# A change to a kernel

A Trainium2 kernel in Tile for eight cores. Each change is traced through the code before it is run; then its result is given, and at the end why.

## The inputs

From the reference program:

~~~python
D_MODEL = 1024
BATCH = 1
SEQ = 1024
DEPTH = 2
GRID_W = 64
CTX_LEN = 256
EPS = 1e-6
DN_HEADS = 4
DN_DK = 128
DN_DV = 128
DN_CHUNK = 64
DN_CONV_W = 3
QK_W = DN_HEADS * DN_DK
V_W = DN_HEADS * DN_DV
QKV_W = 2 * QK_W + V_W
POOL_WINDOWS = (2, 4, 8, 16)
POOL_GROUP = D_MODEL // 8
POOL_WIDTH = len(POOL_WINDOWS) * POOL_GROUP
MIX_WIDTH = V_W + POOL_WIDTH
EVEN_IN = QKV_W + V_W + 4 * DN_HEADS + POOL_WIDTH
SC_CONV_W = 3
N_EXPERTS = 16
D_EXPERT = D_MODEL // 2
EC_CAPACITY_FACTOR = 2
N_EVEN = (DEPTH + 1) // 2
N_ODD = DEPTH // 2
kernel_name = "hybrid_dit_deltanet_pool_shortconv_ecmoe"
_drawn_inputs = setup_float32
def setup_float32(seed: int = 0) -> dict:
    key = jax.random.key(0)
    ks = jax.random.split(key, 24)
    f32 = jnp.float32
    D = D_MODEL
    nrm = lambda k, shape, s: jax.random.normal(k, shape, f32) * s
    dt = jnp.exp(jax.random.uniform(ks[10], (N_EVEN, 2, DN_HEADS), f32, math.log(1e-3), math.log(1e-1)))
    return {
        "x": nrm(ks[0], (BATCH, SEQ, D), 1.0),
        "c": nrm(ks[1], (BATCH, D), 1.0),
        "ctx": nrm(ks[2], (BATCH, CTX_LEN, D), 1.0),
        "c_ctx": nrm(ks[3], (D,), 1.0),
        "ada_w": nrm(ks[4], (DEPTH, D, 6 * D), 0.5 * D ** -0.5),
        "ada_b": nrm(ks[5], (DEPTH, 6 * D), 0.02),
        "norm_mix": 1.0 + nrm(ks[6], (DEPTH, D), 0.02),
        "norm_ffn": 1.0 + nrm(ks[7], (DEPTH, D), 0.02),
        "norm_final": 1.0 + nrm(ks[8], (D,), 0.02),
        "ev_w_in": nrm(ks[9], (N_EVEN, D, EVEN_IN), D ** -0.5),
        "dn_conv": nrm(ks[11], (N_EVEN, DN_CONV_W, QKV_W), DN_CONV_W ** -0.5),
        "dn_a_log": jnp.log(jax.random.uniform(ks[12], (N_EVEN, 2, DN_HEADS), f32, 1.0, 16.0)),
        "dn_dt_bias": dt + jnp.log(-jnp.expm1(-dt)),
        "dn_norm": 1.0 + nrm(ks[13], (N_EVEN, DN_DV), 0.02),
        "pool_w": nrm(ks[14], (N_EVEN, len(POOL_WINDOWS), POOL_GROUP, POOL_GROUP), POOL_GROUP ** -0.5),
        "pool_scale": 1.0 + nrm(ks[15], (N_EVEN, POOL_WIDTH), 0.1),
        "ev_w_out": nrm(ks[16], (N_EVEN, MIX_WIDTH, D), MIX_WIDTH ** -0.5),
        "sc_w_in": nrm(ks[17], (N_ODD, D, 3 * D), D ** -0.5),
        "sc_conv": nrm(ks[18], (N_ODD, SC_CONV_W, D), SC_CONV_W ** -0.5),
        "sc_w_out": nrm(ks[19], (N_ODD, D, D), D ** -0.5),
        "router": nrm(ks[20], (DEPTH, D, N_EXPERTS), D ** -0.5),
        "w_gate": nrm(ks[21], (DEPTH, N_EXPERTS, D, D_EXPERT), D ** -0.5),
        "w_up": nrm(ks[22], (DEPTH, N_EXPERTS, D, D_EXPERT), D ** -0.5),
        "w_down": nrm(ks[23], (DEPTH, N_EXPERTS, D_EXPERT, D), D_EXPERT ** -0.5),
    }
def setup_float32(seed=0):
    import zlib
    import numpy as np
    out = dict(_drawn_inputs(seed))
    spreads = {}
    factors = {'ctx': 6.469,
     'c_ctx': 8.0,
     'norm_mix': 3.894,
     'norm_ffn': 6.113,
     'norm_final': 3.005,
     'dn_norm': 8.0}
    for name, (base, spread) in spreads.items():
        noise = np.random.default_rng([zlib.crc32(name.encode()), seed]).standard_normal(out[name].shape)
        drawn = base * np.exp(spread * noise) if base else spread * noise
        out[name] = __import__('jax').numpy.asarray(drawn.astype(out[name].dtype))
    for name, factor in factors.items():
        out[name] = (out[name] * factor).astype(out[name].dtype)
    return out
def setup_inputs():
    return {k: jnp.asarray(v).astype(jnp.bfloat16) for k, v in setup_float32(0).items()}
~~~

## The kernel

This version passes the check below. Parts that the changes do not touch are left out, as marked.

~~~python
from contextlib import ExitStack
import numpy as np
import concourse.bass as bass
from concourse import mybir
from concourse.libnrt import PhysicalAddress, get_dma_mask_from_physical, logical_to_physical_core_id
F32 = mybir.dt.float32
BF = mybir.dt.bfloat16
F16 = mybir.dt.float16
AF = mybir.ActivationFunctionType
ALU = mybir.AluOpType
AX = mybir.AxisListType
RG = [list(range(8))]
EPS = 1e-6
C8 = ("core_a", "core_b", "hbm")
def input_shard_spec():
    return {
        "ada_w": (None, C8, None),
        "c": (None, C8),
        "c_ctx": (C8,),
        "dn_a_log": (None, "hbm", ("core_a", "core_b")),
        "dn_dt_bias": (None, "hbm", ("core_a", "core_b")),
        "w_gate": (None, C8, None, None),
        "w_up": (None, C8, None, None),
        "w_down": (None, C8, None, None),
    }
def dbg(tc, name, ap):
    pass
# ... lines 28 to 53 left out
def kernel(tc, ins, outs):
    import ml_dtypes
    nc = tc.nc
    V, S, G, T, Y = nc.vector, nc.scalar, nc.gpsimd, nc.tensor, nc.sync
# ... lines 58 to 68 left out
    dr_s = S.partition_id() % 2
    def gather(dst, src, pat, kind="repeat"):
        with tc.collective(replica_groups=RG, shared_outs=[dst], sems=1) as cc:
            inc = cc.remote_dma_broadcast_einops(dst, src, remote_sem=cc.sems[0], **{kind: pat})
            cc.wait_inc(cc.sems[0], inc, acquire=[dst])
    def after(a, b):
        tc.add_manual_dep(a.ins, b.ins.name, mybir.DependencyInfo(mybir.DependencyClass.NoSync, mybir.DependencyReason.DATA), reason="order")
# ... lines 76 to 78 left out
    def ps(dt=F32, n=512):
        return psp.tile([128, n], dt, name="ps", tag="ps")
# ... lines 81 to 87 left out
    cc2 = pp.tile([128, 2], BF, name="cc2")
    Y.dma_start(out=cc2[:, 0:1], in_=ins["c"][0:1, :].rearrange("o p -> p o"))
    Y.dma_start(out=cc2[:, 1:2], in_=ins["c_ctx"][:].rearrange("(p o) -> p o", o=1))
    adaw = pj.tile([128, 6144], BF, name="adaw", tag="adaw")
    Y.dma_start(out=adaw[:, 0:2048], in_=ins["ada_w"][0, :, 0:2048])
    cst = pp.tile([128, 12 * 128], BF, name="cst")
    G.dma_start(out=cst[:], in_=c_b16[:, :])
    rowsA = pp.tile([128, 128], BF, name="rowsA")
# ... lines 96 to 98 left out
    wq = pj.tile([128, 8, 386], BF, name="wq")
    wi = ins["ev_w_in"][0].rearrange("(k p) c -> p k c", p=128)
    wg16 = pj.tile([128, 8, 16], BF, name="wg16")
    Y.dma_start(out=wg16[:], in_=wi[:, :, 2048:2064])
    perm = pp.tile([128, 128], BF, name="perm")
    Y.dma_start(out=perm[:], in_=c_perm[bass.ds(dr, 1), :, :].rearrange("o p c -> (o p) c"))
    xts = []
    def loadx(c):
        if c < 2:
            b = c + dr * (1 - 2 * c)
            src = ins["ctx"][0, bass.ds(b * 128, 128), :]
        else:
            b = (c - 2) + dr * (7 - 2 * (c - 2))
            src = ins["x"][0, bass.ds(b * 128, 128), :]
        xtc = pj.tile([128, 1024], BF, name="xt", tag="xt", bufs=6)
        xts.append(xtc)
        Y.dma_start(out=xtc[:], in_=src)
    for c in range(5):
        loadx(c)
    rowsB = pp.tile([38, 128], BF, name="rowsB")
# ... lines 119 to 127 left out
    ab = pp.tile([128, 2], BF, name="ab")
# ... lines 129 to 134 left out
    identf = pp.tile([128, 128], F32, name="identf")
    G.tensor_copy(identf[:], identb)
    ident16 = pp.tile([128, 128], F16, name="ident16")
    G.tensor_copy(ident16[:], identb)
    rev16 = pp.tile([128, 128], F16, name="rev16")
    G.tensor_copy(rev16[:], cst[:, 384:512])
    triuf = pp.tile([128, 128], F32, name="triuf")
    G.tensor_copy(triuf[:], cst[:, 128:256])
    permf = pp.tile([128, 128], F32, name="permf")
    G.tensor_copy(permf[:], perm[:])
    onesb = pp.tile([128, 128], BF, name="onesb")
    V.memset(onesb[:], 1.0)
    ones16 = pp.tile([128, 128], F16, name="ones16")
    V.memset(ones16[:], 1.0)
    onesf = pp.tile([128, 128], F32, name="onesf")
    V.memset(onesf[:], 1.0)
    nhalf = pp.tile([128, 16], F32, name="nhalf")
    V.memset(nhalf[:], -0.5)
    epsc = pp.tile([128, 1], F32, name="epsc")
    V.memset(epsc[:], EPS)
    phalf = pp.tile([128, 16], F32, name="phalf")
    V.memset(phalf[:], 0.5)
    iorf = pp.tile([128, 128], F32, name="iorf")
    G.iota(iorf[:], [[1, 128]], base=0, channel_multiplier=0, allow_small_or_imprecise_dtypes=True)
    tinyu = pp.tile([128, 128], F32, name="tinyu")
    G.tensor_scalar(tinyu[:], striub, 1e-37, 1.0, op0=ALU.mult, op1=ALU.mult)
    iorow = pp.tile([128, 128], F16, name="iorow")
    G.tensor_copy(iorow[:], iorf[:])
    def rsq(dst, src, scale):
        n = src.shape[1]
        t = pp.tile([128, 16], F32, name="rsqt", tag="rsqt", bufs=4)
        V.tensor_scalar(t[:, 0:n], src, scale, EPS, op0=ALU.mult, op1=ALU.add)
        G.tensor_tensor(out=dst, in0=t[:, 0:n], in1=nhalf[:, 0:n], op=ALU.pow)
    adA = pp.tile([128, 16, 2], F32, name="adA")
    adAr = pp.tile([128, 8, 32], F32, name="adAr")
    colA = pp.tile([128, 128], F32, name="colA")
    colB = pp.tile([128, 38], F32, name="colB")
    colB16 = pp.tile([128, 33], F16, name="colB16")
    colBb = pp.tile([128, 33], BF, name="colBb")
    mdA = pp.tile([128, 16, 2], F32, name="mdA")
    mixT = mp.tile([128, 8, 128], F16, name="mixT")
    sz = mp.tile([128, 512], F32, name="sz")
    QH = mp.tile([128, 1280], F16, name="QH")
    KH = mp.tile([128, 1280], F16, name="KH")
    VH = mp.tile([128, 1280], F16, name="VH")
    rstdx = mp.tile([128, 10], F32, name="rstdx")
    gatec = mp.tile([128, 10, 2], F32, name="gatec")
    DU = mp.tile([128, 10, 128], F32, name="DU")
    qdE = mp.tile([128, 10, 128], F16, name="qdE")
    h16 = mp.tile([128, 8, 128], F16, name="h16")
    wx = pj.tile([128, 8, 386], F16, name="wx")
    wc = pj.tile([128, 8, 386], F16, name="wc", tag="wc")
    bh = pj.tile([128, 8, 4], BF, name="bh")
    xT = pj.tile([128, 8, 1280], BF, name="xT")
    ssx = pj.tile([128, 10], F32, name="ssx")
    rb = pj.tile([128, 1280], F32, name="rb", tag="rb")
    rsh = pj.tile([128, 2, 10], BF, name="rsh")
    up = cv.tile([128, 3, 1284], F16, name="up")
    dg = cv.tile([128, 9, 128], F16, name="dg")
    bcv = cv.tile([128, 3, 2], F32, name="bcv")
    scd = pp.tile([128, 24, 128], BF, name="scd")
    sm = lambda nm: mp.tile([128, 10], F32, name=nm)
    v3 = lambda p, n: p[:, 0:128 * n].rearrange("p (c t) -> p c t", t=128)
    groups = [(0, 256, wc, 1), (256, 512, wx, 259), (768, 512, wx, 771)]
    csh = pp.tile([128, 4], BF, name="csh")
    def ada_part(w, j0, j1, dst, nv):
        p = ps()
        for j in range(j0, j1):
            T.matmul(p[:, 4 * (j - j0):4 * (j - j0) + 4], lhsT=w[:, 128 * j:128 * j + 128], rhs=csh[:], start=True, stop=True)
        n = j1 - j0
        m1 = pp.tile([128, 48, 4], F32, name="adam", tag="adam", bufs=2)
        V.tensor_copy(m1[:, 0:n, :], p[:, 0:4 * n].rearrange("p (a b) -> p a b", b=4))
        V.tensor_add(dst, m1[:, 0:n, 0:nv], m1[:, 0:n, 2:2 + nv])
    def AB(sc, sh, nrm, nm):
        a = pp.tile([128, 8], F32, name=nm + "a")
        V.scalar_tensor_tensor(a[:], sc, 1.0, nrm, op0=ALU.add, op1=ALU.mult)
        return a, sh
    def xsq(c):
        jk = pj.tile([128, 1024], BF, name="jk", tag="jk", bufs=1)
        S.activation(jk[:], xts[c][:], AF.Square, accum_out=ssx[:, c:c + 1])
    def xtr(c):
        p = ps(BF, 1024)
        for k in range(8):
            T.transpose(p[:, 128 * k:128 * k + 128], xts[c][:, 128 * k:128 * k + 128], perm[:])
        V.tensor_copy(xT[:, :, 128 * c:128 * c + 128], p[:].rearrange("p (k t) -> p k t", k=8))
    def rstds(c0, n):
        sl = slice(c0, c0 + n)
        rsq(rstdx[:, sl], ssx[:, sl], 1.0 / 1024)
        V.tensor_copy(rsh[:, 0, sl], rstdx[:, sl])
        V.tensor_sub(rsh[:, 1, sl], rstdx[:, sl], rsh[:, 0, sl])
    def rbrow(c0, n):
        p = ps()
        for c in range(n):
            for v in range(2):
                T.matmul(p[:, 128 * c:128 * c + 128], lhsT=rsh[:, v, c0 + c:c0 + c + 1].broadcast_to([128, 128]), rhs=perm[:], start=(v == 0), stop=(v == 1))
        S.copy(rb[:, 128 * c0:128 * (c0 + n)], p[:, 0:128 * n])
    pend = []
    def evac():
        for a in pend:
            V.tensor_mul(*a)
        pend.clear()
    def project(g, bs, now=True):
        (t0, n, w, u0) = groups[g]
        for b in bs:
            p = ps()
            for k in range(8):
                T.matmul(p[:, 0:n], lhsT=w[:, k, 128 * b:128 * b + 128], rhs=xT[:, k, t0:t0 + n], start=(k == 0), stop=(k == 7))
            pend.append((up[:, b, u0:u0 + n], p[:, 0:n], rb[:, t0:t0 + n]))
            if now:
                evac()
    rowp = {}
    def decayA(c0, n):
        p = rowp[c0] = ps()
        for i in range(n):
            T.matmul(p[:, 128 * i:128 * i + 128], lhsT=ld[:, c0 + i:c0 + i + 1].broadcast_to([128, 128]), rhs=triuf[:], start=(i == 0), stop=(i == n - 1), skip_group_check=True)
        if c0:
            S.activation(qdE[:, c0:c0 + n, :], v3(p, n), AF.Exp)
    def decayB(c0, n):
        p = rowp[c0]
        T.matmul(v3(p, n), lhsT=identb, rhs=nmask.unsqueeze(1).broadcast_to([128, n, 128]), start=False, stop=True, skip_group_check=True)
        for i in range(n):
            c = c0 + i
            S.activation(DU[:, c, :], p[:, 128 * i:128 * i + 128], AF.Exp, bias=ngam[:, c:c + 1])
    ET = mybir.EngineType
    es_man = ExitStack()
    es_man.enter_context(tc.manual_schedule(engines={ET.PE, ET.Activation, ET.DVE}))
    ccf = pp.tile([128, 2], F32, name="ccf")
    V.tensor_scalar(ccf[:], cc2[:], -80.0, None, op0=ALU.max)
    cs = pp.tile([128, 2], F32, name="cs")
# ... lines 264 to 269 left out
    ada_part(adaw, 0, 16, adA[:], 2)
    gather(adAr[:], adA[:].rearrange("p a b -> p (a b)"), "R p f -> S p R f")
    for b in (1, 0, 2):
        V.tensor_copy(wq[0:1, 0, 128 * b:128 * b + 1], adA[0:1, 0, 0:1])
# ... lines 274 to 276 left out
    xown = mp.tile([128, 1024], BF, name="xown")
    Y.dma_start(out=xown[:], in_=ins["x"][0, bass.ds(pid * 128, 128), :])
    plm = mp.tile([128, 4, 128], F16, name="plm")
    Y.dma_start(out=plm[:], in_=c_pool[:, :].rearrange("p (g c) -> p g c", g=4))
    pwb = mp.tile([128, 4, 128], BF, name="pwb")
    Y.dma_start(out=pwb[:], in_=ins["pool_w"][0].rearrange("g c d -> c g d"))
    adaw1 = pj.tile([128, 6144], BF, name="adaw1")
    Y.dma_start(out=adaw[:, 2048:6144], in_=ins["ada_w"][0, :, 2048:6144])
    Y.dma_start(out=adaw1[:], in_=ins["ada_w"][1])
    wzp = mp.tile([128, 8, 1024], BF, name="wzp", tag="wzp")
# ... lines 287 to 328 left out
    sso = mp.tile([128, 1], F32, name="sso")
    jk = pj.tile([128, 1024], BF, name="jk", tag="jk", bufs=1)
# ... lines 331 to 337 left out
    rso = mp.tile([128, 1], F32, name="rso")
# ... lines 339 to 356 left out
    gb4 = pj.tile([128, 4, 2], F32, name="gb4")
    V.tensor_copy(gb4[:], pg[:, 0:8].rearrange("p (a b) -> p a b", b=2))
    gbi = pj.tile([128, 2, 2], F32, name="gbi")
    V.tensor_add(gbi[:], gb4[:, 0:2, :], gb4[:, 2:4, :])
    abf = mp.tile([128, 2], F32, name="abf")
    V.tensor_copy(abf[:], ab[:])
    V.tensor_add(gbi[:, :, 1:2], gbi[:, :, 1:2], abf[:, 1:2].unsqueeze(1).broadcast_to([128, 2, 1]))
    rsp = pj.tile([128, 10], F32, name="rsp")
# ... lines 365 to 372 left out
    ea = mp.tile([128, 1], F32, name="ea")
# ... lines 374 to 399 left out
    xn = mp.tile([128, 1024], F16, name="xn")
# ... lines 401 to 406 left out
    adB = pp.tile([128, 80], F32, name="adB")
    ada_part(adaw, 16, 48, adB[:, 0:32].unsqueeze(2), 1)
    ada_part(adaw1, 0, 48, adB[:, 32:80].unsqueeze(2), 1)
    adBr = pj.tile([128, 1280], F32, name="adBr", tag="wc")
    adBv = adBr[:, 0:640].rearrange("p (r f) -> p r f", r=8)
    gather(adBv, adB[:], "R p f -> S p R f")
    mdB = pp.tile([128, 80], F32, name="mdB")
    bs4 = pj.tile([128, 3, 4], F32, name="bs4")
    V.tensor_copy(bs4[:], pb[:, 0:12].rearrange("p (a b) -> p a b", b=4))
    bsum = pj.tile([128, 3, 2], F32, name="bsum")
    V.tensor_add(bsum[:], bs4[:, :, 0:2], bs4[:, :, 2:4])
    bneg = pj.tile([128, 3, 2], F32, name="bneg")
# ... lines 419 to 421 left out
    wsum = pj.tile([128, 3], F32, name="wsum")
# ... lines 423 to 436 left out
    pss = psp.tile([128, 512], F32, name="pss", tag="ps")
    rqs, skb, rki = sm("rqs"), sm("skb"), sm("rki")
    def conv(b):
        H = (QH, KH, VH)[b]
        sqs = []
        for (t0, n, w, u0) in groups:
# ... lines 443 to 447 left out
            if b < 2:
                sq = cv.tile([128, 512], BF, name="sq", tag="sq", bufs=3)
# ... lines 450 to 473 left out
    def load_expert(layer, nm, gate=None):
        src, sh = {"wut": ("w_up", [128, 2, 8, 512]), "wgt": ("w_gate", [128, 2, 8, 512]), "wdt": ("w_down", [128, 2, 4, 1024])}[nm]
        t = pe.tile(sh, BF, name=nm, tag=nm)
        for e in range(2):
            if gate is not None:
                V.tensor_copy(t[0:1, e, 0, 0:1], gate)
            Y.dma_start(out=t[:, e], in_=ins[src][layer, e].rearrange("(k p) f -> p k f", p=128))
        wts.setdefault(layer, {})[nm] = t
    rtf, rtb = [], []
    for layer in range(2):
        rt = pp.tile([128, 8, 16], BF, name="rt", tag="rt", bufs=2)
        Y.dma_start(out=rt[:], in_=ins["router"][layer].rearrange("(k p) e -> p k e", p=128))
        r = pp.tile([128, 8, 16], F32, name="rtf", tag="rtf", bufs=2)
# ... lines 487 to 490 left out
    big = lambda nm, dt=F16, n=128, tag=None: dp.tile([128, 10, n], dt, name=nm, tag=tag or nm)
    QS = ((0, 4), (4, 3), (7, 3))
# ... lines 493 to 495 left out
    def hilo(col):
        hl = pp.tile([128, 2, 8], BF, name="hl", tag="hl", bufs=8)
        V.tensor_copy(hl[:, 0, :], col)
        V.tensor_sub(hl[:, 1, :], col, hl[:, 0, :])
        return hl
    def rowform(col, nm, hl=None):
        r = prp[0].tile([128, 1024], F32, name="row" + nm, tag="row" + nm, bufs=1)
        if hl is None:
            hl = hilo(col)
        for q in range(2):
            p = ps()
            for k in range(4):
                for v in range(2):
                    T.matmul(p[:, 128 * k:128 * k + 128], lhsT=hl[:, v, 4 * q + k:4 * q + k + 1].broadcast_to([128, 128]), rhs=identb, start=(v == 0), stop=(v == 1))
            S.copy(r[:, 512 * q:512 * q + 512], p[:])
        return r
    def brow(B2, layer):
        pbr = ps()
        for k in range(8):
            T.matmul(pbr[:, 0:16], lhsT=B2[:, k:k + 1].broadcast_to([128, 128]), rhs=rtf[layer][:, k, :], start=(k == 0), stop=(k == 7))
        BR = pp.tile([128, 16], F32, name=f"BR{layer}")
        V.tensor_copy(BR[:], pbr[:, 0:16])
        return BR
    def moe_rows0():
        sh, sc, g2 = mdB[:, 8:16], mdB[:, 16:24], mdB[:, 24:32]
        A2, B2 = AB(sc, sh, colA[:, 112:120], "m20")
        return rowform(A2[:], "A2"), rowform(B2, "B2"), rowform(g2, "g2"), brow(B2, 0)
    l1r = {}
    def prep1():
        A2, B2 = AB(mdB[:, 64:72], mdB[:, 56:64], colA[:, 120:128], "m21")
        for nm, col in (("g1", mdB[:, 48:56]), ("A2", A2[:]), ("B2", B2), ("g2", mdB[:, 72:80])):
            l1r[nm + "hl"] = hilo(col)
        l1r["BR"] = brow(B2, 1)
    def row1(nm):
        l1r[nm] = rowform(None, nm, l1r[nm + "hl"])
    U = big("U")
    QK = big("QK")
    X = big("X")
    Yt = big("Yt")
    KV = big("KV", F16, 256)
# ... lines 536 to 538 left out
    def prep(q):
# ... lines 540 to 548 left out
        t1 = dp.tile([128, 4, 128], F16, name="t1", tag="t1", bufs=2)
# ... lines 550 to 553 left out
    def k_half(c0, n=5):
        p = ps(F16, 1024)
        for i in range(n):
            T.transpose(p[:, 128 * i:128 * i + 128], KH[:, 128 * (c0 + i):128 * (c0 + i) + 128], ident16[:])
        sl = slice(c0, c0 + n)
        V.tensor_tensor(out=KV[:, sl, 0:128], in0=v3(p, n), in1=sb(egc, c0, n), op=ALU.mult)
        V.tensor_tensor(out=Kd[:, sl, :], in0=v3(p, n), in1=sb(kdc, c0, n), op=ALU.mult)
    def v_half(c0, n=5):
        p = ps(F16, 1024)
        for i in range(n):
            T.transpose(p[:, 128 * i:128 * i + 128], VH[:, 128 * (c0 + i):128 * (c0 + i) + 128], ident16[:])
        for i in range(n):
            S.mul(KV[:, c0 + i, 128:256], p[:, 128 * i:128 * i + 128], rki[:, c0 + i:c0 + i + 1])
# ... lines 567 to 572 left out
    es_cv.close()
    prp.append(es.enter_context(tc.sbuf_pool(name="pr", bufs=1, side="right", reuse_waits="tile")))
    x1 = prp[0].tile([128, 1024], F32, name="x1")
    prep(1)
# ... lines 577 to 597 left out
    plr = pj.tile([128, 512], F16, name="plr")
    S.copy(plr[:], pl[:])
    wob = mp.tile([128, 8, 1024], BF, name="wob", tag="wzp")
    Y.dma_start(out=wob[:], in_=ins["ev_w_out"][0].rearrange("(k p) c -> p k c", p=128))
    for lv in range(1, 7):
        Um = Ums[lv]
        for qi, (c0, n) in enumerate(QS):
            p = ps()
            for i in range(n):
                T.matmul(p[:, 128 * i:128 * i + 128], lhsT=Um[:, c0 + i, :], rhs=X[:, c0 + i, :], start=True, stop=True)
            S.mul(Pn[:, c0:c0 + n, :], v3(p, n), -1.0)
        for qi, (c0, n) in enumerate(QS):
            sl = slice(c0, c0 + n)
            if lv < 6:
                p3 = ps()
                onact = qi < 2
                for i in range(n):
                    T.matmul(p3[:, 128 * i:128 * i + 128], lhsT=Yt[:, c0 + i, :], rhs=Pn[:, c0 + i, :], start=True, stop=not onact)
                    if onact:
                        T.matmul(p3[:, 128 * i:128 * i + 128], lhsT=ident16[:], rhs=X[:, c0 + i, :], start=False, stop=True)
                if onact:
                    S.copy(X[:, sl, :], v3(p3, n))
                else:
                    V.tensor_tensor(out=X[:, sl, :], in0=X[:, sl, :], in1=v3(p3, n), op=ALU.add)
            p2 = ps()
            for i in range(n):
                T.matmul(p2[:, 128 * i:128 * i + 128], lhsT=Pn[:, c0 + i, :], rhs=Yt[:, c0 + i, :], start=True, stop=True)
            V.tensor_tensor(out=Yt[:, sl, :], in0=Yt[:, sl, :], in1=v3(p2, n), op=ALU.add)
        if lv == 3:
            for (c0, n) in ((2, 4), (6, 4)):
                p = ps()
                for i in range(n):
                    c = c0 + i
                    T.matmul(p[:, 128 * i:128 * i + 128], lhsT=KH[:, 128 * c:128 * c + 128], rhs=QH[:, 128 * c:128 * c + 128], start=True, stop=True)
                V.tensor_tensor(out=QK[:, c0:c0 + n, :], in0=v3(p, n), in1=DU[:, c0:c0 + n, :], op=ALU.mult)
        if lv == 1:
            k_half(0)
        if lv == 2:
            k_half(5)
        if lv == 3:
            pgm = ps()
            for g in range(4):
                T.matmul(pgm[:, 128 * g:128 * g + 128], lhsT=plr[:, 128 * g:128 * g + 128], rhs=plm[:, g, :], start=True, stop=True)
            gmr = pj.tile([128, 512], F16, name="gmr")
            V.tensor_copy(gmr[:], pgm[:])
        if lv == 4:
            ppl = ps()
            for g in range(4):
                T.matmul(ppl[:, 128 * g:128 * g + 128], lhsT=pwb[:, g, :], rhs=gmr[:, 128 * g:128 * g + 128], start=True, stop=True)
            for g in range(4):
                S.mul(mixT[:, 4 + g, :], ppl[:, 128 * g:128 * g + 128], colB[:, 33 + g:34 + g])
    es_man.close()
    WU = big("WU", F16, 256)
    MT = big("MT")
    RT = big("RT")
    for g in range(5):
        c0 = 2 * g
        p = ps()
        for i in range(2):
            T.matmul(p[:, 256 * i:256 * i + 256], lhsT=Yt[:, c0 + i, :], rhs=KV[:, c0 + i, :], start=True, stop=True)
        for i in range(2):
            S.mul(WU[:, c0 + i, :], p[:, 256 * i:256 * i + 256], skb[:, c0 + i:c0 + i + 1])
        p2 = ps()
        for i in range(2):
            c = c0 + i
            T.matmul(p2[:, 128 * i:128 * i + 128], lhsT=WU[:, c, 0:128], rhs=Kd[:, c, :], start=True, stop=True)
            if g > 0:
                T.matmul(p2[:, 256 + 128 * i:256 + 128 * i + 128], lhsT=WU[:, c, 0:128], rhs=QK[:, c, :], start=True, stop=True)
        V.tensor_tensor(out=MT[:, c0:c0 + 2, :], in0=cdI[:, c0:c0 + 2, :], in1=v3(p2, 2), op=ALU.subtract)
        if g > 0:
            V.tensor_tensor(out=RT[:, c0:c0 + 2, :], in0=qd[:, c0:c0 + 2, :], in1=p2[:, 256:512].rearrange("p (c t) -> p c t", t=128), op=ALU.subtract)
    osend = dp.tile([128, 8, 128], F16, name="osend")
    St = big("St")
    for c in range(10):
        if c < 9:
            p = ps()
            T.matmul(p[:, 0:128], lhsT=Kd[:, c, :], rhs=WU[:, c, 128:256], start=True, stop=(c == 0))
            if c > 0:
                T.matmul(p[:, 0:128], lhsT=MT[:, c, :], rhs=St[:, c, :], start=False, stop=True)
            lastst = V.tensor_copy(St[:, c + 1, :], p[:, 0:128])
        if c >= 2:
            p = ps()
            T.matmul(p[:, 0:128], lhsT=QK[:, c, :], rhs=WU[:, c, 128:256], start=True, stop=False)
            T.matmul(p[:, 0:128], lhsT=RT[:, c, :], rhs=St[:, c, :], start=False, stop=True)
            cc_ = c - 2
            S.mul(osend[:, bass.ds(cc_ + dr_s * (7 - 2 * cc_), 1), :].rearrange("p a b -> p (a b)"), p[:, 0:128], rqs[:, c:c + 1])
    orecv = dp.tile([128, 8, 128], F16, name="orecv")
    gather(orecv[:], osend[:], "R p S f -> S p R f", kind="rearrange")
    scdop = V.tensor_tensor(out=scd[:], in0=identb.unsqueeze(1).broadcast_to([128, 24, 128]), in1=colBb[:, 9:33].unsqueeze(2).broadcast_to([128, 24, 128]), op=ALU.mult)
    after(scdop, lastst)
    g1r = rowform(mdB[:, 0:8], "g1")
    rows0 = moe_rows0()
    prep1()
    def head(hd, xres, A2r, q):
        if not hd:
            hd += [prp[0].tile([128, 1024], F32, name="tt", tag="tt", bufs=1), pp.tile([128, 2], F32, name="ssm", tag="ssm", bufs=2), []]
        tt, ss, tps = hd
        sl = slice(512 * q, 512 * q + 512)
        V.tensor_mul(tt[:, sl], xres[:, sl], A2r[:, sl])
        pj_ = ps()
        S.activation(pj_[:], xres[:, sl], AF.Square, accum_out=ss[:, q:q + 1])
    hd0, hd1 = [], []
    orv = orecv[:].rearrange("p (h d) f -> p h d f", d=2)
    p = ps()
    pv = p[:].rearrange("p (h f) -> p h f", h=4)
    T.matmul(pv, lhsT=ident16[:], rhs=orv[:, :, 0, :], start=True, stop=False)
    T.matmul(pv, lhsT=rev16[:], rhs=orv[:, :, 1, :], start=False, stop=True)
    osq = dp.tile([128, 512], F32, name="osq")
    S.activation(osq[:], p[:], AF.Square)
    ss4 = dp.tile([128, 4], F32, name="ss4")
    V.tensor_reduce(ss4[:], osq[:].rearrange("p (h f) -> p h f", h=4), axis=AX.X, op=ALU.add)
    rs4 = dp.tile([128, 4], F32, name="rs4")
    rsq(rs4[:], ss4[:], 1.0 / 128)
    on = dp.tile([128, 512], F16, name="on")
    for h in range(4):
        V.scalar_tensor_tensor(on[:, 128 * h:128 * h + 128], p[:, 128 * h:128 * h + 128], rs4[:, h:h + 1], sz[:, 128 * h:128 * h + 128], op0=ALU.mult, op1=ALU.mult)
    p = ps(F16, 1024)
    for h in range(4):
        T.transpose(p[:, 128 * h:128 * h + 128], on[:, 128 * h:128 * h + 128], ident16[:])
    V.tensor_scalar(mixT[:, 0:4, :], p[:, 0:512].rearrange("p (h f) -> p h f", h=4), colB[:, 37:38], None, op0=ALU.mult)
    for q in range(2):
        p = ps()
        for k in (4, 5, 6, 7, 0, 1, 2, 3):
            T.matmul(p[:], lhsT=mixT[:, k, :], rhs=wob[:, k, 512 * q:512 * q + 512], start=(k == 4), stop=(k == 3))
        sl = slice(512 * q, 512 * q + 512)
        V.tensor_mul(x1[:, sl], p[:], g1r[:, sl])
        V.tensor_add(x1[:, sl], x1[:, sl], xown[:, sl])
        head(hd0, x1, rows0[0], q)
    es_dl.close()
    es_pb.close()
    es_mix.close()
    dbg(tc, "x1", x1[:])
    lp = es.enter_context(tc.sbuf_pool(name="l1", bufs=1, reuse_waits="tile"))
    swi = lp.tile([128, 8, 3072], BF, name="swi")
    def moe(layer, rows, xres, hd, hook1, hookB):
        A2r, B2r, g2r, BR = rows
        wgt, wut, wdt = (wts[layer][nm] for nm in ("wgt", "wut", "wdt"))
        with tc.sbuf_pool(name=f"moe{layer}", bufs=1, reuse_waits="tile") as qp:
            es_m = ExitStack()
            es_m.enter_context(tc.manual_schedule(engines={ET.PE, ET.Activation, ET.DVE}))
            tt, ss, tps = hd
            rs = qp.tile([128, 1], F32, name="rs")
            hi = qp.tile([128, 8, 128], BF, name="hi", tag="xg", bufs=2)
            lo = qp.tile([128, 8, 128], BF, name="lo", tag="xg", bufs=2)
            pl = ps()
            for q in range(2):
                p = ps()
                for k in range(4):
                    T.transpose(p[:, 128 * k:128 * k + 128], tt[:, 512 * q + 128 * k:512 * q + 128 * k + 128], identf[:])
                tps.append(p)
            for q in range(2):
                pq = tps[q][:].rearrange("p (k t) -> p k t", k=4)
                S.copy(hi[:, 4 * q:4 * q + 4, :], pq)
                if q == 1:
                    V.tensor_add(rs[:], ss[:, 0:1], ss[:, 1:2])
                    rsq(rs[:], rs[:], 1.0 / 1024)
                V.tensor_tensor(out=lo[:, 4 * q:4 * q + 4, :], in0=pq, in1=hi[:, 4 * q:4 * q + 4, :], op=ALU.subtract)
                for v, h in enumerate((hi, lo)):
                    for k in range(4 * q, 4 * q + 4):
                        T.matmul(pl[:, 0:16], lhsT=h[:, k, :], rhs=rtb[layer][:, k, :], start=(q == 0 and v == 0 and k == 0), stop=(q == 1 and v == 1 and k == 7))
            lg = qp.tile([128, 16], F32, name="lg")
            V.scalar_tensor_tensor(lg[:], pl[:, 0:16], rs[:], BR[:], op0=ALU.mult, op1=ALU.add)
            mx = qp.tile([128, 1], F32, name="mx")
            V.tensor_reduce(mx[:], lg[:], axis=AX.X, op=ALU.max, negate=True)
            aff = qp.tile([128, 16], F32, name="aff")
            sme = qp.tile([128, 1], F32, name="sme")
            S.activation(aff[:], lg[:], AF.Exp, bias=mx[:], scale=1.0, accum_out=sme[:])
            V.reciprocal(sme[:], sme[:])
            V.tensor_scalar(aff[:], aff[:], sme[:], None, op0=ALU.mult)
            ac = qp.tile([128, 8, 2], F32, name="ac")
            gather(ac[:], aff[:].rearrange("p (s e) -> p s e", e=2), "R p S f -> S p R f", kind="rearrange")
            h2b = qp.tile([128, 1024], F16, name="h2b", tag="xg", bufs=2)
            V.scalar_tensor_tensor(h2b[:], tt[:], rs[:], B2r[:], op0=ALU.mult, op1=ALU.add)
            h2a = qp.tile([128, 8, 1024], F16, name="h2a", tag="h2a")
            gather(h2a[:], h2b[:], "R p f -> S p R f")
            hookB(0)
            Sg = qp.tile([128, 8, 2, 128], BF, name="Sg")
            ars, dgs = [], []
            for e in range(2):
                ar = qp.tile([128, 1024], F32, name="ar", tag="ar", bufs=2)
                for q in range(2):
                    p = ps()
                    for b in range(4):
                        T.matmul(p[:, 128 * b:128 * b + 128], lhsT=ac[:, 4 * q + b, e:e + 1].broadcast_to([128, 128]), rhs=identf[:], start=True, stop=True)
                    S.copy(ar[:, 512 * q:512 * q + 512], p[:])
                ars.append(ar)
            def diag(e):
                d = prp[0].tile([128, 8, 128], F32, name="d", tag="tt", bufs=1)
                arv = ars[e][:].rearrange("p (b t) -> p b t", b=8)
                G.tensor_tensor(out=d[:], in0=arv, in1=ac[:, :, e:e + 1].broadcast_to([128, 8, 128]), op=ALU.subtract)
                G.tensor_tensor(out=d[:], in0=d[:], in1=tinyu[:].unsqueeze(1).broadcast_to([128, 8, 128]), op=ALU.subtract)
                dgs.append(d)
            def compare(e, C, b):
                ar, sc, m = ars[e], ac[:, b, e:e + 1], 128 * (b + 1)
                if b < 7:
                    V.tensor_scalar(C[:, b, m:1024], ar[:, m:1024], sc, None, op0=ALU.is_le)
                if b > NR:
                    V.tensor_scalar(C[:, b, 128 * NR:128 * b], ar[:, 128 * NR:128 * b], sc, None, op0=ALU.is_lt)
            def later(e, C, b, kr):
                jk = qp.tile([128, 1024], BF, name="jk", tag="ys", bufs=2)
                m = 128 * (b + 1)
                S.activation(jk[:, m:1024], C[:, b, m:1024], AF.Copy, scale=-1.0, bias=1.0, accum_out=kr[:, b:b + 1])
            def count(pr, C, b):
                for i in range(b + 1 if b < NR else NR, 8):
                    if i != b:
                        T.matmul(pr[:, i:i + 1], lhsT=C[:, b, 128 * i:128 * i + 128], rhs=onesb[:, 0:1], start=(b == 0 and i == 1), stop=False, skip_group_check=True)
            def select(e, pr, kr):
                D = qp.tile([128, 8, 128], BF, name="D", tag=("Eq", "sg")[e], bufs=1)
                V.tensor_scalar(D[:], dgs[e][:], 0.0, None, op0=ALU.is_lt)
                if e == 0:
                    diag(1)
                for i in range(8):
                    T.matmul(pr[:, i:i + 1], lhsT=D[:, i, :], rhs=onesb[:, 0:1], start=False, stop=(i == 7), skip_group_check=True)
                rk = qp.tile([128, 8], F16, name="rk", tag="rk", bufs=2)
                V.tensor_add(rk[:], pr[:, 0:8], kr[:])
                for h in range(2):
                    V.tensor_tensor(out=Sg[:, 4 * h:4 * h + 4, e, :], in0=iorow[:].unsqueeze(1).broadcast_to([128, 4, 128]), in1=rk[:, 4 * h:4 * h + 4].unsqueeze(2).broadcast_to([128, 4, 128]), op=ALU.is_equal)
            def fetch(e):
                xg = qp.tile([128, 8, 128], F16, name="xg", tag="xg", bufs=2)
                for q in range(2):
                    p = ps()
                    for k in range(4 * q, 4 * q + 4):
                        for b in range(8):
                            T.matmul(p[:, 128 * (k - 4 * q):128 * (k - 4 * q) + 128], lhsT=h2a[:, b, 128 * k:128 * k + 128], rhs=Sg[:, b, e, :], start=(b == 0), stop=(b == 7))
                    (V.tensor_copy if q and e else S.copy)(xg[:, 4 * q:4 * q + 4, :], p[:].rearrange("p (k t) -> p k t", k=4))
                return xg
            def hidden(e, xg):
                pG, pU = ps(), ps()
                for f in range(4):
                    for k in range(8):
                        T.matmul(pG[:, 128 * f:128 * f + 128], lhsT=wgt[:, e, k, 128 * f:128 * f + 128], rhs=xg[:, k, :], start=(k == 0), stop=(k == 7))
                sg = qp.tile([128, 512], F32, name="sg", tag="sg", bufs=1)
                S.activation(sg[:], pG[:], AF.Silu)
                for f in range(4):
                    for k in range(8):
                        T.matmul(pU[:, 128 * f:128 * f + 128], lhsT=wut[:, e, k, 128 * f:128 * f + 128], rhs=xg[:, k, :], start=(k == 0), stop=(k == 7))
                hid = qp.tile([128, 512], BF, name="hid", tag="hid", bufs=2)
                V.tensor_mul(hid[:], sg[:], pU[:])
                return hid
            def down(e, hid):
                ys = qp.tile([128, 2, 512], BF, name="ys", tag="ys", bufs=2)
                ya = qp.tile([128, 2, 8, 512], BF, name="ya", tag=("h2a", "big")[e])
                for q in range(2):
                    p = ps()
                    for f in range(4):
                        T.matmul(p[:], lhsT=hid[:, 128 * f:128 * f + 128], rhs=wdt[:, e, f, 512 * q:512 * q + 512], start=(f == 0), stop=(f == 3))
                    V.scalar_tensor_tensor(ys[:, q, :], p[:], gt[:, e:e + 1], g2r[:, 512 * q:512 * q + 512], op0=ALU.mult, op1=ALU.mult)
                    gather(ya[:, q], ys[:, q, :], "R p f -> S p R f")
                return ya
            NR = 3
            krs = []
            for e in range(2):
                kr = qp.tile([128, 8], F32, name="kr", tag="kr", bufs=2)
                G.memset(kr[:], 0.0)
                krs.append(kr)
            diag(0)
            C = qp.tile([128, 8, 1024], BF, name="C", tag="big")
            pr = ps()
            for b in range(8):
                compare(0, C, b)
                if b < NR:
                    later(0, C, b, krs[0])
                count(pr, C, b)
            hook1(h2a)
            select(0, pr, krs[0])
            ahl = qp.tile([128, 8, 2, 2], BF, name="ahl")
            V.tensor_copy(ahl[:, :, :, 0], ac[:])
            V.tensor_sub(ahl[:, :, :, 1], ac[:], ahl[:, :, :, 0])
            C = qp.tile([128, 8, 1024], BF, name="C", tag="big")
            for b in range(8):
                compare(1, C, b)
                if b < NR:
                    later(1, C, b, krs[1])
            xg0 = fetch(0)
            pr = ps()
            for b in range(8):
                count(pr, C, b)
            select(1, pr, krs[1])
            SgA = qp.tile([128, 16, 128], BF, name="SgA")
            STa = qp.tile([128, 8, 2, 128], BF, name="STa")
            gather(SgA[:].rearrange("p (r e) t -> p r (e t)", e=2), Sg[:].rearrange("p b e t -> p b (e t)"), "R p S f -> S p R f", kind="rearrange")
            hid0 = hidden(0, xg0)
            xg1 = fetch(1)
            pgt = ps()
            for e in range(2):
                for b in range(8):
                    T.matmul(pgt[:, 2 * e:2 * e + 2], lhsT=Sg[:, b, e, :], rhs=ahl[:, b, e, :], start=(b == 0), stop=(b == 7))
            g4 = qp.tile([128, 2, 2], F32, name="g4")
            V.tensor_copy(g4[:], pgt[:, 0:4].rearrange("p (a b) -> p a b", b=2))
            gt = qp.tile([128, 2], F32, name="gt")
            V.tensor_add(gt[:], g4[:, :, 0], g4[:, :, 1])
            yal = [down(0, hid0)]
            hid1 = hidden(1, xg1)
            yal.append(down(1, hid1))
            for h in range(2):
                p = ps(BF, 1024)
                for i in range(8):
                    T.transpose(p[:, 128 * i:128 * i + 128], SgA[:, 8 * h + i, :], identb)
                S.copy(STa[:, 4 * h:4 * h + 4, :, :].rearrange("p r e t -> p (r e t)"), p[:])
            es_m.close()
            pc = [ps(), ps()]
            for e in range(2):
                for q in range(2):
                    for r in range(8):
                        T.matmul(pc[q][:], lhsT=STa[:, r, e, :], rhs=yal[e][:, q, r, :], start=(e == 0 and r == 0), stop=(e == 1 and r == 7), skip_group_check=True)
            for q in range(2):
                V.tensor_add(xres[:, 512 * q:512 * q + 512], xres[:, 512 * q:512 * q + 512], pc[q][:])
    def load_swi(js, gate, cp):
        for j in js:
            cp(swi[0:1, 0, 1024 * j:1024 * j + 1], gate)
        for j in js:
            Y.dma_start(out=swi[:, :, 1024 * j:1024 * j + 1024], in_=ins["sc_w_in"][0].rearrange("(k p) c -> p k c", p=128)[:, :, 1024 * j:1024 * j + 1024])
    load_swi((1,), x1[0:1, 0:1], V.tensor_copy)
    def hookB_0(b):
        for nm in ("g1", "A2"):
            row1(nm)
    moe(0, rows0, x1, hd0, lambda h2a: load_swi((2, 0), h2a[0:1, 7, 0:1], S.copy), hookB_0)
    g1r = l1r["g1"]
    A1, B1 = AB(mdB[:, 40:48], mdB[:, 32:40], colA[:, 104:112], "m11")
    with tc.sbuf_pool(name="scm", bufs=1, reuse_waits="tile") as qp:
        swo = qp.tile([128, 8, 1024], BF, name="swo")
        V.tensor_copy(swo[0:1, 0, 0:1], x1[0:1, 1023:1024])
        Y.dma_start(out=swo[:], in_=ins["sc_w_out"][0].rearrange("(k p) c -> p k c", p=128))
        load_expert(1, "wut", x1[0:1, 0:1])
        ss = qp.tile([128, 1], F32, name="ss")
        rs = qp.tile([128, 1], F32, name="rs")
        jk = qp.tile([128, 1024], F32, name="jk")
        S.activation(jk[:], x1[:], AF.Square, accum_out=ss[:])
        rsq(rs[:], ss[:], 1.0 / 1024)
        xn = qp.tile([128, 1024], F16, name="xn")
        V.tensor_scalar(xn[:], x1[:], rs[:], None, op0=ALU.mult)
        row1("g2")
        row1("B2")
        p = ps(F16, 1024)
        for k in range(8):
            T.transpose(p[:, 128 * k:128 * k + 128], xn[:, 128 * k:128 * k + 128], ident16[:])
        hT = qp.tile([128, 8, 128], F16, name="hT")
        for k in range(8):
            if k % 2:
                V.tensor_scalar(hT[:, k, :], p[:, 128 * k:128 * k + 128], A1[:, k:k + 1], B1[:, k:k + 1], op0=ALU.mult, op1=ALU.add)
            else:
                S.activation(hT[:, k, :], p[:, 128 * k:128 * k + 128], AF.Identity, scale=A1[:, k:k + 1], bias=B1[:, k:k + 1])
        pad = qp.tile([128, 8, 130], BF, name="pad")
        gcs = qp.tile([128, 8, 128], F32, name="gcs")
        def proj(j, q):
            p = ps()
            for i in range(4):
                m = 1024 * j + 128 * (4 * q + i)
                for k in range(8):
                    T.matmul(p[:, 128 * i:128 * i + 128], lhsT=swi[:, k, m:m + 128], rhs=hT[:, k, :], start=(k == 0), stop=(k == 7))
            return p
        for q in range(2):
            pc = proj(1, q)
            S.copy(gcs[:, 4 * q:4 * q + 4, :], v3(pc, 4))
            px = proj(2, q)
            V.tensor_mul(pad[:, 4 * q:4 * q + 4, 1:129], gcs[:, 4 * q:4 * q + 4, :], v3(px, 4))
        edge = qp.tile([128, 2, 8], BF, name="edge")
        V.tensor_copy(edge[:, 0, :], pad[:, :, 1])
        V.tensor_copy(edge[:, 1, :], pad[:, :, 128])
        eall = qp.tile([128, 8, 16], BF, name="eall")
        gather(eall[:], edge[:].rearrange("p a b -> p (a b)"), "R p f -> S p R f")
        load_expert(1, "wgt", eall[0:1, 0, 0:1])
        load_expert(1, "wdt", eall[0:1, 0, 0:1])
        epad = qp.tile([128, 10, 16], BF, name="epad")
        V.memset(epad[:], 0.0)
        V.tensor_copy(epad[:, 1:9, :], eall[:])
        V.tensor_copy(pad[:, :, 0], epad[:, bass.ds(pid_v, 1), 8:16].rearrange("p a b -> p (a b)"))
        V.tensor_copy(pad[:, :, 129], epad[:, bass.ds(pid_v + 2, 1), 0:8].rearrange("p a b -> p (a b)"))
        uT = qp.tile([128, 8, 128], BF, name="uT")
        for q in range(2):
            pb = proj(0, q)
            gbs = qp.tile([128, 4, 128], F32, name="gbs", tag="gbs", bufs=2)
            S.copy(gbs[:], v3(pb, 4))
            pcv = ps()
            for i in range(4):
                k = 4 * q + i
                for t in range(3):
                    T.matmul(pcv[:, 128 * i:128 * i + 128], lhsT=scd[:, 8 * t + k, :], rhs=pad[:, k, t:t + 128], start=(t == 0), stop=(t == 2))
            V.tensor_mul(uT[:, 4 * q:4 * q + 4, :], gbs[:], v3(pcv, 4))
        for q in range(2):
            p = ps()
            for k in range(8):
                T.matmul(p[:], lhsT=uT[:, k, :], rhs=swo[:, k, 512 * q:512 * q + 512], start=(k == 0), stop=(k == 7))
            sl = slice(512 * q, 512 * q + 512)
            V.tensor_mul(jk[:, sl], p[:], g1r[:, sl])
            V.tensor_add(x1[:, sl], x1[:, sl], jk[:, sl])
            head(hd1, x1, l1r["A2"], q)
    dbg(tc, "x3", x1[:])
    rows1 = tuple(l1r[n] for n in ("A2", "B2", "g2", "BR"))
    nfr = prp[0].tile([128, 1024], BF, name="nfr", tag="rowg1", bufs=1)
    Y.dma_start(out=nfr[:], in_=ins["norm_final"][:].partition_broadcast(128))
    def warm(b):
        p = ps()
        for i in range(10):
            T.matmul(p[:], lhsT=identb, rhs=cst[:, 512:1024], start=True, stop=True)
    moe(1, rows1, x1, hd1, lambda h: None, warm)
    oa = pe.tile([128, 8, 1024], BF, name="oa", tag="wut")
    G.memset(oa[:], 0.0)
    with tc.sbuf_pool(name="fin", bufs=1) as qp:
        ss = qp.tile([128, 2], F32, name="ss")
        rs = qp.tile([128, 1], F32, name="rs")
        jk = qp.tile([128, 1024], BF, name="jk")
        xg_ = qp.tile([128, 1024], F32, name="xg_")
        for q in range(2):
            sl = slice(512 * q, 512 * q + 512)
            S.activation(jk[:, sl], x1[:, sl], AF.Square, accum_out=ss[:, q:q + 1])
        V.tensor_add(rs[:], ss[:, 0:1], ss[:, 1:2])
        rsq(rs[:], rs[:], 1.0 / 1024)
        for q in range(2):
            sl = slice(512 * q, 512 * q + 512)
            V.tensor_mul(xg_[:, sl], x1[:, sl], nfr[:, sl])
        ob = qp.tile([128, 2, 512], BF, name="ob")
        V.tensor_scalar(ob[:, 0], xg_[:, 0:512], rs[:], None, op0=ALU.mult)
        S.mul(ob[:, 1], xg_[:, 512:1024], rs[:])
        oaq = oa[:].rearrange("p (q r) c -> p q (r c)", q=2).rearrange("p q (r c) -> p q r c", c=512)
        with tc.collective(replica_groups=RG, shared_outs=[oa[:]], sems=2) as cc:
            for arm in tc.SwitchCoreId([ET.Pool], n=512):
                rank = arm.logical % 8
                chip = arm.logical - rank
                def route(src):
                    ps_, pd = (logical_to_physical_core_id(chip + k, arm.node_id_4, trn_type="TRN2") for k in (src, 0))
                    return get_dma_mask_from_physical(ps_, pd), PhysicalAddress.from_phys(pd)
                total = 1 + sum(bin(route(k)[0]).count("1") for k in range(1, 8))
                mask, pa = route(rank)
                for q in range(2):
                    if rank:
                        cc.remote_dma(oaq[:, q, rank], ob[:, q], remote_sem=cc.sems[q], pid=int(pa.pnc), routing_id=arm.pa.rid, dma_engine_mask=mask)
                    else:
                        cc.remote_sem_update(cc.sems[q], pid=int(pa.pnc), routing_id=arm.pa.rid, dma_engine_mask=mask & -mask)
                if not rank:
                    for q in range(2):
                        cc.wait_inc(cc.sems[q], total, acquire=[oaq[:, q]])
        ov = out[0].rearrange("(r p) (q c) -> q p r c", p=128, q=2)
        for q in range(2):
            Y.dma_start(out=ov[q, :, 0], in_=ob[:, q])
        for q in range(2):
            Y.dma_start(out=ov[q, :, 1:8], in_=oaq[:, q, 1:8])
    es.close()
~~~

## The check

Each version is built for the chip and then run in the instruction-level simulator with its race detector on. The run must end, and the outputs must be finite and agree with the reference within bounds. A version can fail by a data race, a semaphore race, a deadlock, NaN or inf, wrong values, a read of memory that it has not written, or a refusal by the build. The simulator fills memory that was never written with NaN and refuses most reads of bytes that still belong to an earlier tile. Tile gives a tile its slot at its first write; tiles of one tag take their slots in the order in which the code first writes them, while other ready work may be reordered; a deadlock over slots is found when the kernel is built.

## Change 1, to the kernel above

~~~diff
--- before.py
+++ after.py
@@ -821,13 +821,15 @@
                             T.matmul(p[:, 128 * (k - 4 * q):128 * (k - 4 * q) + 128], lhsT=h2a[:, b, 128 * k:128 * k + 128], rhs=Sg[:, b, e, :], start=(b == 0), stop=(b == 7))
                     (V.tensor_copy if q and e else S.copy)(xg[:, 4 * q:4 * q + 4, :], p[:].rearrange("p (k t) -> p k t", k=4))
                 return xg
-            def hidden(e, xg):
+            def hidden(e, xg, mid=None):
                 pG, pU = ps(), ps()
                 for f in range(4):
                     for k in range(8):
                         T.matmul(pG[:, 128 * f:128 * f + 128], lhsT=wgt[:, e, k, 128 * f:128 * f + 128], rhs=xg[:, k, :], start=(k == 0), stop=(k == 7))
                 sg = qp.tile([128, 512], F32, name="sg", tag="sg", bufs=1)
                 S.activation(sg[:], pG[:], AF.Silu)
+                if mid:
+                    mid()
                 for f in range(4):
                     for k in range(8):
                         T.matmul(pU[:, 128 * f:128 * f + 128], lhsT=wut[:, e, k, 128 * f:128 * f + 128], rhs=xg[:, k, :], start=(k == 0), stop=(k == 7))
@@ -872,11 +874,12 @@
             pr = ps()
             for b in range(8):
                 count(pr, C, b)
-            select(1, pr, krs[1])
             SgA = qp.tile([128, 16, 128], BF, name="SgA")
             STa = qp.tile([128, 8, 2, 128], BF, name="STa")
-            gather(SgA[:].rearrange("p (r e) t -> p r (e t)", e=2), Sg[:].rearrange("p b e t -> p b (e t)"), "R p S f -> S p R f", kind="rearrange")
-            hid0 = hidden(0, xg0)
+            def second():
+                select(1, pr, krs[1])
+                gather(SgA[:].rearrange("p (r e) t -> p r (e t)", e=2), Sg[:].rearrange("p b e t -> p b (e t)"), "R p S f -> S p R f", kind="rearrange")
+            hid0 = hidden(0, xg0, second)
             xg1 = fetch(1)
             pgt = ps()
             for e in range(2):
@@ -988,7 +991,7 @@
     Y.dma_start(out=nfr[:], in_=ins["norm_final"][:].partition_broadcast(128))
     def warm(b):
         p = ps()
-        for i in range(10):
+        for i in range(6):
             T.matmul(p[:], lhsT=identb, rhs=cst[:, 512:1024], start=True, stop=True)
     moe(1, rows1, x1, hd1, lambda h: None, warm)
     oa = pe.tile([128, 8, 1024], BF, name="oa", tag="wut")
~~~

### Trace

1. The diff, hunk by hunk.
 - `hidden(e, xg, mid=None)`: a new parameter. `mid()` is called after `S.activation(sg[:], pG[:], AF.Silu)` and before the `pU` matmuls. Touched: tag `sg` (bufs=1), the `ps` tiles `pG` and `pU`, and the issue order on PE, Activation and DVE.
 - `select(1, pr, krs[1])` and the `SgA` gather move into `second()`, passed as `mid` by `hidden(0, xg0, second)`. Touched: `D`, `pr`, `rk`, `Sg[:, :, 1, :]`, `SgA` and the gather's semaphore.
 - `warm`: 10 matmuls become 6 into one `ps` tile.

2. Names in `second()`. It is called inside `hidden(0, xg0, second)`, while the code is still being traced. `pr` is rebound by `pr = ps()` before `for b in range(8): count(pr, C, b)` and is not rebound between there and the call. `krs[1]` was appended in the `for e in range(2)` loop and filled by `later(1, C, b, krs[1])` for b = 0, 1, 2, over a `G.memset(kr[:], 0.0)`. `SgA` is created before the closure runs. The bytes that `select(1, ...)` reads come from the same earlier writers as before. The names close.

3. Does `select(1)` still find its diagonal input? `dgs[1]` is appended by `diag(1)`, called inside `select(0, ...)`, and that call stands before `fetch(0)`. `D` for e = 1 reads `dgs[1]`. That closes.

4. Readers of what moved. `fetch(1)` reads `Sg[:, b, 1, :]` and stands after `hidden(0, xg0, second)` in the code, so it follows `second()`. The `pgt` matmuls with e = 1 also follow it, and the transposes of `SgA[:, 8 * h + i, :]` stand later still. `fetch(0)` reads only `Sg[:, b, 0, :]`. No read of `Sg` or `SgA` comes before its write in code order.

5. The pool tags in the moved code. In `select`: `D = qp.tile([128, 8, 128], BF, name="D", tag=("Eq", "sg")[e], bufs=1)`. For e = 0 the tag is `Eq`; for e = 1 it is `sg`. In `hidden`: `sg = qp.tile([128, 512], F32, name="sg", tag="sg", bufs=1)`. Per partition `D` takes 8 × 128 × 2 = 2048 bytes and `sg` takes 512 × 4 = 2048 bytes, so one slot of 2048 bytes serves both, and there is exactly one.

6. First writes in tag `sg` before the change, in code order: `D` of `select(1)`, then `sg` of `hidden(0)`, then `sg` of `hidden(1)`. `D`'s last readers are the eight matmuls `lhsT=D[:, i, :]`, all inside `select`, so the slot was free before `S.activation(sg[:], ...)` of `hidden(0)` needed it. Each `sg` was last read by `V.tensor_mul(hid[:], sg[:], pU[:])` in its own call.

7. First writes in tag `sg` after the change: `sg` of `hidden(0)` by `S.activation(sg[:], pG[:], AF.Silu)`, then `D` by `V.tensor_scalar(D[:], dgs[e][:], 0.0, None, op0=ALU.is_lt)` within `mid()`, then `sg` of `hidden(1)`. A slot goes to a tile at its first write, and tiles of one tag are first written in code order, so `D` cannot be placed ahead of `sg`. Question: is `sg` released before `D` needs the slot?

8. The last reader of `sg` in `hidden(0)` is `V.tensor_mul(hid[:], sg[:], pU[:])`. It stands after the `mid()` call and after the 32 `pU` matmuls (f = 0..3, k = 0..7). The release of `sg` therefore depends on an instruction that is traced after `D`'s write. With bufs=1 there is no second slot to give `D`.

9. Could that multiply be moved in front of `D`'s write? The block is entered with `es_m.enter_context(tc.manual_schedule(engines={ET.PE, ET.Activation, ET.DVE}))` and left with `es_m.close()` after the `STa` copies, so `hidden(0)` lies inside it. DVE and PE keep their written order there. On DVE the order is:
 - `V.tensor_scalar(D[:], ...)`;
 - `V.tensor_add(rk[:], pr[:, 0:8], kr[:])`;
 - two `V.tensor_tensor(out=Sg[...])`;
 - `V.tensor_mul(hid[:], sg[:], pU[:])`.
 The first of these waits for the release of `sg`, and the release waits for the last. The Trainium skill's PSUM page calls the VectorE queue strict FIFO, so the hardware would not bypass the blocked instruction either.

10. A second path closes the same cycle through PE. `T.matmul(pr[:, i:i + 1], lhsT=D[:, i, :], ...)` for i = 0..7 needs `D` and stands on PE ahead of the first `T.matmul(pU[:, 128 * f:...` with f = 0, k = 0. The `pU` matmuls therefore wait for `D`, the multiply waits for `pU`, the release of `sg` waits for the multiply, and `D` waits for the release. Even with DVE order set aside, PE order keeps the ring closed.

11. Could the pool's `reuse_waits="tile"` let `D` take the slot early? The pool is opened with `bufs=1, reuse_waits="tile"`. Whatever the granularity of the reuse wait, `D` covers all 2048 bytes of the slot and `sg` is one tile read whole by the multiply. A wait on that tile is a wait on the multiply. An overwrite without such a wait would spoil `sg` before its read, which is ruled out because the slot is released only after the last reader of `sg`. The wait remains and can never be met.

12. Trips: `moe(0, ...)` runs first, so the cycle appears in layer 0 at the first `hidden(0, xg0, second)`. `moe(1, ...)` would repeat it. `hidden(1, xg1)` has `mid=None`, so `if mid:` skips the call and that trip adds nothing.

13. PSUM. The `ps` tag's buffer count is in lines left out. `pr` now stays live over `pG`; first writes come in the order `pr`, `pG`, `pU`. `pr`'s release needs `V.tensor_add(rk[:], ...)`, which sits behind the blocked `D`. No separate failure can be shown from this without the buffer count, and none is needed.

14. `pr`'s accumulation group. `count` opens it with `start=(b == 0 and i == 1)`, and `select` ends it with `stop=(i == 7)`. Between the two, PE now also runs `fetch(0)`'s successors, the `pG` matmuls with `start=(k == 0)`. Those go to another `ps` tile. The Trainium skill's PSUM page limits what a `first_mm` clears to its own 2 KiB bank, and `pG` is 512 × 4 = 2048 bytes, a full bank of its own. The bits for `pr` are not disturbed.

15. The gather inside `second()`. It reads all of `Sg` after both halves are written, and its `cc.wait_inc` uses the collective's own `cc.sems[0]`. All eight cores run the same code in the same order: this gather, then `down(0, ...)`'s two, then `down(1, ...)`'s two. No semaphore count changes.

16. `warm`: six matmuls, each `start=True, stop=True`, into one tile that nothing reads. The operands `identb` and `cst[:, 512:1024]` are unchanged. Fewer trips remove no wait that a later line relies on. That hunk is harmless.

17. Weighing. The moved names, indices, `Sg` reads, `pr` group, gather and `warm` all hold. One fault is certain on every schedule: `D` of `select(1)` shares the single-slot tag `sg` with the Silu output that is still to be read, and that read stands behind `D` on DVE and behind `D`'s matmuls on PE. The forecast is a deadlock over slots, found when the kernel is built, in layer 0.

Verdict before the run: it deadlocks (chance of passing: 3 in 100).

### Result

The version deadlocked.

~~~text
concourse.bass_interp.DeadlockException: Deadlock detected!
Tile nfr_2889 (needed by I-2890, InstDMACopy from kernel.py::991) is waiting for a slot of tag 'rowg1' of pool 'pr' (bufs=1); all of that tag's slots are held by rowg1_1881.
Tile D_2202 (needed by I-2203, InstTensorScalarPtr from kernel.py::806) is waiting for a slot of tag 'sg' of pool 'moe0' (bufs=1); all of that tag's slots are held by sg_2200.
If the tiles on a line above must be live at the same time, raise bufs= for their tag or give some of them another tag.
Core 0, ins I-2204, InstMatmult from kernel.py::810 deadlocked waiting for instruction I-2203, InstTensorScalarPtr from kernel.py::806 to complete in instruction I-2204
Core 0, ins I-2205, InstMatmult from kernel.py::810 deadlocked waiting for instruction I-2203, InstTensorScalarPtr from kernel.py::806 to complete in instruction I-2205
Core 0, ins I-2205, InstMatmult from kernel.py::810 deadlocked waiting for instruction I-2204, InstMatmult from kernel.py::810 to start in instruction I-2205
Core 0, ins I-2206, InstMatmult from kernel.py::810 deadlocked waiting for instruction I-2204, InstMatmult from kernel.py::810 to start in instruction I-2206
Core 0, ins I-2207, InstMatmult from kernel.py::810 deadlocked waiting for instructi
~~~

## Trying a fix

Steps 7 to 9 found this: `D_2202`, written by I-2203 at line 806, waits for tag `sg`, held by `sg_2200`; I-2204 and I-2205 are step 10's matmuls. `nfr_2889` merely waits downstream. The message is cut. `D` needs a slot outside `sg`; `Eq` is already free and costs nothing.

~~~diff
--- before.py
+++ after.py
@@ -803,5 +803,5 @@
                         T.matmul(pr[:, i:i + 1], lhsT=C[:, b, 128 * i:128 * i + 128], rhs=onesb[:, 0:1], start=(b == 0 and i == 1), stop=False, skip_group_check=True)
             def select(e, pr, kr):
-                D = qp.tile([128, 8, 128], BF, name="D", tag=("Eq", "sg")[e], bufs=1)
+                D = qp.tile([128, 8, 128], BF, name="D", tag="Eq", bufs=1)
                 V.tensor_scalar(D[:], dgs[e][:], 0.0, None, op0=ALU.is_lt)
                 if e == 0:
~~~

Both `D` tiles now take `Eq`. The first is last read by the eight matmuls of `select(0)`, which precede `fetch(0)` on PE, so the second waits only on earlier work. `sg` then holds only Silu outputs, each read before the next. Both tags keep their 2048 bytes, so space does not grow. What remains is the unprinted `ps` count, with `pr` and `pG` live together; the three tiles live at the router make a shortage unlikely. Chance of passing: 93 in 100.

The patched version passed the check.

The run confirms that moving `D` to `Eq` removes the deadlock, in both layers, since `moe` serves both, and that the `ps` buffers suffice; the patched version was not run on a chip. It cures the fault and keeps the move of `select(1)` and the gather. The cut in `warm` passed along with the rest and was not tested alone. Another tag is not the only remedy: the message also names a larger `bufs`, and a second slot for `sg` would break the same wait at 2048 more bytes per partition. That was not run.

## Why change 1 failed

The rule comes from the order of first writes in one tag and from the written order that `manual_schedule` fixes on PE, Activation and DVE: with `bufs=1`, a tile can be placed only if neither data nor that fixed order puts the holder's last read behind the new tile's first write. Before the change `D` of `select(1)` came first in `sg`, and its last reads, the matmuls of `select(1)`, waited for nothing in `hidden(0)`.

On a chip. The build stops while the instructions are being ordered, so no program exists and nothing reaches a chip.

The trace in hindsight. The forecast was right, by the right cause. Steps 7 to 10 decided it, and they hold. Step 13 left the `ps` buffer count open because its pool lies in lines left out; the patched version keeps that longer life of `pr` and passes, which settles the doubt for the build and the simulator. The trace named no second fault, and the run showed none.

To carry over. When a call is moved between the write and the last read of a tile, list every tile the call allocates and compare tags: with one slot, the holder's last read must not wait, through data or through the fixed order on an engine, for anything that stands behind the first write of another tile of the same tag.
